# A change to a kernel

A Trainium2 kernel in Tile. Each change is traced through the code before it is run; then its result is given, and at the end why.

## The inputs

From the reference program:

~~~python
D_MODEL = 1024
BATCH = 1
SEQ = 256
DEPTH = 1
D_MIX = D_MODEL
D_POOL = D_MIX // 2
D_ATTN = D_MIX - D_POOL
POOL_WINDOWS = (2, 4, 8, 16)
N_POOL_GROUPS = len(POOL_WINDOWS)
POOL_GROUP_DIM = D_POOL // N_POOL_GROUPS
HEAD_DIM = 64
N_HEADS = D_ATTN // HEAD_DIM
DILATION_PAIRS = ((128, 1), (512, 4), (2048, 16))
Q_BLOCK = 128
D_PROJ_IN = D_POOL + 3 * D_ATTN
D_FF = 2816
N_MOD = 9
EPS = 1e-6
kernel_name = "hybrid_pool_dilated_attn_macaron_block"
_drawn_inputs = setup_inputs
def setup_inputs(seed: int = 0) -> dict:
    key = jax.random.key(seed)
    ks = jax.random.split(key, 20)
    f32 = jnp.float32
    L, D = DEPTH, D_MODEL
    def nrm(k, shape, fan_in, mult=1.0):
        return jax.random.normal(k, shape, f32) * (mult * fan_in ** -0.5)
    def gain(k, shape):
        return 1.0 + 0.05 * jax.random.normal(k, shape, f32)
    return {
        "x": jax.random.normal(ks[0], (BATCH, SEQ, D), f32),
        "c": jax.random.normal(ks[1], (BATCH, D), f32),
        "w_ada": nrm(ks[2], (L, D, N_MOD * D), D, 0.5),
        "b_ada": 0.02 * jax.random.normal(ks[3], (L, N_MOD * D), f32),
        "g_ffn1": gain(ks[4], (L, D)),
        "w1_gate": nrm(ks[5], (L, D, D_FF), D),
        "w1_up": nrm(ks[6], (L, D, D_FF), D),
        "w1_down": nrm(ks[7], (L, D_FF, D), D_FF),
        "g_mix": gain(ks[8], (L, D)),
        "w_in": nrm(ks[9], (L, D, D_PROJ_IN), D),
        "w_pool": nrm(ks[10], (L, N_POOL_GROUPS, POOL_GROUP_DIM, POOL_GROUP_DIM), POOL_GROUP_DIM),
        "pool_scale": gain(ks[11], (L, D_POOL)),
        "w_out": nrm(ks[12], (L, D_MIX, D), D_MIX),
        "g_ffn2": gain(ks[13], (L, D)),
        "w2_gate": nrm(ks[14], (L, D, D_FF), D),
        "w2_up": nrm(ks[15], (L, D, D_FF), D),
        "w2_down": nrm(ks[16], (L, D_FF, D), D_FF),
        "g_final": gain(ks[17], (D,)),
    }
def setup_inputs(seed=0):
    import zlib
    import numpy as np
    out = dict(_drawn_inputs(seed))
    spreads = {}
    factors = {'b_ada': 2.884, 'g_ffn1': 7.643, 'g_mix': 5.079, 'pool_scale': 5.448, 'g_ffn2': 7.552}
    for name, (base, spread) in spreads.items():
        noise = np.random.default_rng([zlib.crc32(name.encode()), seed]).standard_normal(out[name].shape)
        drawn = base * np.exp(spread * noise) if base else spread * noise
        out[name] = jnp.asarray(drawn.astype(out[name].dtype))
    for name, factor in factors.items():
        out[name] = (out[name] * factor).astype(out[name].dtype)
    return out
~~~

## The kernel

This version passes the check below.

~~~python
from contextlib import ExitStack
import numpy as np
import concourse.bass as bass
import concourse.tile as tile
from concourse import mybir
from concourse.bass import ts
from concourse.masks import make_identity
from concourse._compat import with_exitstack
F32 = mybir.dt.float32
F32R = mybir.dt.float32r
AF = mybir.ActivationFunctionType
ALU = mybir.AluOpType
AX = mybir.AxisListType
P = 128
S = 256
NT = S // P
D = 1024
KD = D // P
DFF = 2816
NCH = DFF // 256
NMOD = 9
HEADS = 8
DH = 64
WINDOWS = (2, 4, 8, 16)
EPS = 1e-6
SH1, SC1, GT1, SH2, SC2, GT2, SH3, SC3, GT3 = range(NMOD)
LEAD = 4
HOLD = 4
AHEAD = 5
URGENT = 400
TURN = 2
T2 = 3
WOUT = (2, 0, 1, 3)
ADA = -100
RAW = 4
PARTS = 11
def plan():
    def pairs(m):
        return [("ada", (m * KD + 2 * i, m * KD + 2 * i + 1)) for i in range(KD // 2)]
    def both(sc, sh):
        return [("ada", (sc * KD + j, sh * KD + j)) for j in range(KD)]
    def ffn(f, first):
        units = []
        for ci in range(first, NCH):
            units += [("gu", (f, ci, 0)), ("gu", (f, ci, 1))]
            if 0 < ci < NCH - HOLD + 1:
                units.append(("down", (f, ci - 1)))
        return units + [("down", (f, ci)) for ci in range(NCH - HOLD, NCH)]
    def weave(main, extra, start, stop):
        out, done = [], 0
        for i, u in enumerate(main):
            out.append(u)
            upto = min(max(i + 1 - start, 0), stop - start) * len(extra) // (stop - start)
            out += extra[done:upto]
            done = max(done, upto)
        return out
    order = []
    lead, third = both(SC1, SH1), both(SC3, SH3)
    for j in range(KD):
        order += [lead[j], ("lead", (0, j))]
    f1 = ffn(0, LEAD)
    f1 = f1[:2] + [("down", (0, ci)) for ci in range(LEAD - 1)] + f1[2:]
    order += weave(f1, pairs(GT1) + both(SC2, SH2) + pairs(GT2), 2, len(f1) - 4)
    mix = [("win", (ci, h)) for ci in (1, 2, 3, 0) for h in range(2)] + [("wout", i) for i in WOUT]
    order += weave(mix, third, 4, 10)
    f2 = ffn(1, 0)
    order += weave(f2, pairs(GT3), 8, len(f2) - 8)
    return order
def pack(inp):
    def f(name):
        return np.asarray(inp[name])
    adaT = f("w_ada")[0].T.reshape(NMOD * KD, P, D)
    gu, down = [], []
    for i in (1, 2):
        g = f(f"w{i}_gate")[0].reshape(KD, P, NCH, 256)
        u = f(f"w{i}_up")[0].reshape(KD, P, NCH, 256)
        gu.append(np.stack([g, u], axis=3))
        down.append(f(f"w{i}_down")[0].reshape(NCH, 2, P, D))
    win = f("w_in")[0].reshape(2, 4, P, 4, 512)
    wout = f("w_out")[0].reshape(4, 2, P, D)
    order = plan()
    w = np.empty((len(order), P, 2048), np.float32)
    for i, (kind, a) in enumerate(order):
        if kind == "ada":
            w[i].reshape(P, 2, D)[:] = adaT[list(a)].transpose(1, 0, 2)
        elif kind == "lead":
            w[i].reshape(P, LEAD, 2, 256)[:] = gu[a[0]][a[1], :, :LEAD]
        elif kind == "gu":
            w[i].reshape(P, 4, 2, 256)[:] = gu[a[0]][4 * a[2]:4 * a[2] + 4, :, a[1]].transpose(1, 0, 2, 3)
        elif kind == "down":
            w[i].reshape(P, 2, D)[:] = down[a[0]][a[1]].transpose(1, 0, 2)
        elif kind == "win":
            w[i].reshape(P, 4, 512)[:] = win[a[1], :, :, a[0]].transpose(1, 0, 2)
        else:
            w[i].reshape(P, 2, D)[:] = wout[a].transpose(1, 0, 2)
    vec = np.concatenate([
        f("b_ada")[0].reshape(NMOD * KD, P).T,
        f("g_ffn1")[0].reshape(KD, P).T,
        f("g_mix")[0].reshape(KD, P).T,
        f("g_ffn2")[0].reshape(KD, P).T,
        f("pool_scale")[0].reshape(4, P).T,
    ], axis=1)
    x = f("x")[0].reshape(NT, P, D).transpose(1, 0, 2).reshape(P, NT * D)
    wpool = f("w_pool")[0].transpose(1, 0, 2).reshape(P, 4 * P)
    return {
        "w": w, "vec": np.ascontiguousarray(vec), "x": np.ascontiguousarray(x),
        "c": np.ascontiguousarray(f("c")), "gf": np.ascontiguousarray(f("g_final")).reshape(1, D),
        "wpool": np.ascontiguousarray(wpool), "band": band(), "bias": bias_table(),
    }
def band():
    t = np.arange(S)
    out = np.zeros((P, 4, 2 * P + 16), np.float32)
    for g, win in enumerate(WINDOWS):
        cnt = np.minimum(t + 1, win).astype(np.float64)
        d = t[None, :] - t[:, None]
        b = np.where((d >= 0) & (d < win), 1.0 / cnt[None, :], 0.0) - (d == 0)
        out[:, g, :P + 16] = b[:P, :P + 16]
        out[:, g, P + 16:] = b[P:, P:]
    return out
def bias_table():
    d = P + np.arange(P)[:, None] - np.arange(S)[None, :]
    cnt = (d <= 128).astype(int) + (d % 4 == 0) + (d % 16 == 0)
    ok = (d >= 0) & (cnt > 0)
    out = np.empty((P, HEADS, S), np.float32)
    for h in range(HEADS):
        slope = 2.0 ** -(8.0 * (h + 1) / HEADS)
        out[:, h] = np.where(ok, slope * d - np.log(np.maximum(cnt, 1)), 1e30)
    return out.reshape(P, HEADS * S)
@with_exitstack
def block_kernel(ctx, tc, w, vec, x, c, gf, wpool, bandd, biasd, out):
    nc = tc.nc
    order = plan()
    const = ctx.enter_context(tc.tile_pool(name="const", bufs=1))
    rawp = ctx.enter_context(tc.tile_pool(name="rawp", bufs=RAW))
    hip = ctx.enter_context(tc.tile_pool(name="hip", bufs=PARTS))
    lop = ctx.enter_context(tc.tile_pool(name="lop", bufs=PARTS))
    npool = ctx.enter_context(tc.tile_pool(name="npool", bufs=3))
    work = ctx.enter_context(tc.tile_pool(name="work", bufs=2))
    dram = ctx.enter_context(tc.tile_pool(name="dram", bufs=1, space=bass.MemoryType.DRAM))
    accp = ctx.enter_context(tc.tile_pool(name="accp", bufs=4, space=bass.MemoryType.PSUM))
    psp = ctx.enter_context(tc.tile_pool(name="psp", bufs=4, space=bass.MemoryType.PSUM))
    mm = nc.tensor.matmul
    urgent = lambda: tc.high_priority(offset=URGENT)
    ffn1_pool = tc.tile_pool(name="ffn1", bufs=1, reuse_waits="tile")
    fp = [ffn1_pool.__enter__()]
    h = const.tile([P, NT * D], F32, name="h")
    crow = work.tile([P, D], F32, name="crow", tag="gt", bufs=1)[0:1, :]
    vecs = const.tile([P, vec.shape[1]], F32, name="vecs")
    nc.sync.dma_start(h[:, 0:D], x[:, 0:D])
    nc.scalar.dma_start(crow, c)
    nc.sync.dma_start(h[:, D:2 * D], x[:, D:2 * D])
    nc.scalar.dma_start(vecs, vec)
    G1, PS = NMOD * KD, NMOD * KD + 3 * KD
    mod = const.tile([P, NMOD * KD], F32, name="mod")
    acol = const.tile([P, 3 * KD], F32, name="acol")
    ident = const.tile([P, P], F32, name="ident")
    make_identity(nc, ident)
    gains = const.tile([P, 3 * KD], F32, name="gains")
    mhalf = const.tile([P, 1], F32, name="mhalf")
    nc.gpsimd.memset(mhalf, -0.5)
    deps = const.tile([P, 1], F32, name="deps")
    nc.gpsimd.memset(deps, D * EPS)
    ones = const.tile([1, P], F32, name="ones")
    nc.vector.memset(ones, 1.0)
    cb = const.tile([P, D], F32, name="cb")
    pos = [0]
    ready = {}
    done_mod = set()
    place = {u: i for i, u in enumerate(order)}
    def fetch():
        i = pos[0]
        pos[0] += 1
        kind, a = order[i]
        raw = rawp.tile([P, 2048], F32, name=f"raw{i}", tag="raw")
        nc.sync.dma_start(raw, w[i])
        if kind == "ada":
            with tc.high_priority(offset=ADA if i >= 2 * KD else 0):
              for s, m in enumerate(a):
                nc.vector.tensor_tensor_reduce(
                    raw[:, ts(s, D)], raw[:, ts(s, D)], cb, 1.0, vecs[:, m:m + 1], ALU.mult, ALU.add, mod[:, m:m + 1])
                done_mod.add(m)
            return
        his, los = [], []
        for s in range(2):
            hi = hip.tile([P, 1024], F32R, name=f"hi{i}_{s}", tag="hi")
            lo = lop.tile([P, 1024], F32R, name=f"lo{i}_{s}", tag="lo")
            n = 1024 // (2 if i == 1 else 1)
            for o in range(0, 1024, n):
                src = raw[:, s * 1024 + o:s * 1024 + o + n]
                nc.scalar.copy(hi[:, o:o + n], src)
                nc.vector.tensor_tensor(lo[:, o:o + n], src, hi[:, o:o + n].bitcast(F32), ALU.subtract)
            his.append(hi)
            los.append(lo)
        ready[(kind, a)] = (his, los)
    def cols(halves, i):
        return halves[i // 2][:, ts(i % 2, 512)]
    def want(kind, a):
        i = place[(kind, a)]
        n = sum(1 for k, _ in order[i + 1:pos[0]] if k != "ada") if pos[0] > i else -1
        while pos[0] < len(order) and n < AHEAD:
            n += order[pos[0]][0] != "ada"
            fetch()
        return ready[(kind, a)]
    def split(hi_ap, lo_ap, src):
        nc.scalar.copy(hi_ap, src)
        nc.vector.tensor_tensor(lo_ap, src, hi_ap.bitcast(F32), ALU.subtract)
    def rstd(t, tag):
        ss = work.tile([P, 2], F32, name=f"ss{tag}", tag="ss")
        for b in range(2):
            sq = work.tile([P, 512], F32, name=f"sq{tag}{b}", tag="t2", bufs=T2)
            nc.scalar.activation(sq, h[:, t * D + b * 512:t * D + b * 512 + 512], AF.Square, accum_out=ss[:, b:b + 1])
            if b == 0:
                nc.gpsimd.tensor_tensor(ss[:, 0:1], ss[:, 0:1], deps, ALU.add)
        v = work.tile([P, 1], F32, name=f"v{tag}", tag="v")
        nc.gpsimd.tensor_tensor(v, ss[:, 0:1], ss[:, 1:2], ALU.add)
        r = work.tile([P, 1], F32, name=f"r{tag}", tag="r")
        nc.gpsimd.tensor_tensor(r, v, mhalf, ALU.pow)
        return r
    def turn(src, name):
        pt = psp.tile([P, 4, P], F32, name=name, tag="ps")
        for i in range(4):
            nc.tensor.transpose(pt[:, i, :], src[:, ts(i, P)], ident)
        return pt
    def new_n(tag):
        return (npool.tile([P, KD, P], F32R, name=f"nh{tag}", tag="nh"),
                npool.tile([P, KD, P], F32R, name=f"nl{tag}", tag="nl"))
    def norm_rows(t, tag):
        r = rstd(t, tag)
        xs = []
        for b in range(2):
            xs.append(work.tile([P, 512], F32, name=f"xs{tag}{b}", tag="t2", bufs=T2))
            nc.scalar.activation(xs[b], h[:, t * D + b * 512:t * D + b * 512 + 512], AF.Copy, scale=r)
        return xs
    def norm_mod(xs, which, shm, tag):
        nh, nl = new_n(tag)
        for b in range(2):
            pt = turn(xs[b], f"xt{tag}{b}")
            with urgent():
                n32 = work.tile([P, 4, P], F32, name=f"n32{tag}{b}", tag="t2", bufs=T2)
                for i in range(4):
                    j = 4 * b + i
                    a, s = acol[:, which * KD + j:which * KD + j + 1], mod[:, shm * KD + j:shm * KD + j + 1]
                    if b == 0:
                        nc.scalar.activation(n32[:, i, :], pt[:, i, :], AF.Identity, bias=s, scale=a)
                    else:
                        nc.vector.tensor_scalar(n32[:, i, :], pt[:, i, :], a, s, ALU.mult, ALU.add)
                split(nh[:, 4 * b:4 * b + 4, :], nl[:, 4 * b:4 * b + 4, :], n32)
        return nh, nl
    def scale_cols(which, scm, lo=0, hi=KD):
        assert all(m * KD + j in done_mod for j in range(lo, hi) for m in (scm, scm - 1))
        nc.vector.scalar_tensor_tensor(
            acol[:, which * KD + lo:which * KD + hi], mod[:, scm * KD + lo:scm * KD + hi], 1.0,
            gains[:, which * KD + lo:which * KD + hi], ALU.add, ALU.mult)
    def gate_rows(gtm, factor):
        assert all(gtm * KD + j in done_mod for j in range(KD))
        pt = psp.tile([KD, P], F32, name=f"gp{gtm}", tag="ps")
        nc.tensor.transpose(pt, mod[:, ts(gtm, KD)], ident)
        sb = work.tile([KD, P], F32, name=f"gs{gtm}", tag="gs", bufs=1)
        nc.scalar.activation(sb, pt, AF.Copy, scale=factor)
        d = dram.tile([KD, P], F32, name=f"gd{gtm}", tag=f"gd{gtm}")
        nc.scalar.dma_start(d, sb)
        g = work.tile([P, D], F32, name=f"gt{gtm}", tag="gt", bufs=1)
        nc.scalar.dma_start(g, d.rearrange("(o a) b -> o (a b)", o=1).to_broadcast([P, D]))
        return g
    def residual(t, accs, g, tag):
        for b in range(2):
            tmp = work.tile([P, 512], F32, name=f"res{tag}{t}{b}", tag="t2", bufs=T2)
            nc.vector.tensor_tensor(tmp, accs[b], g[:, ts(b, 512)], ALU.mult)
            hs = h[:, t * D + b * 512:t * D + b * 512 + 512]
            nc.vector.tensor_tensor(hs, hs, tmp, ALU.add)
    def gemm(ps, nh, nl, k, whi, wlo, first, last):
        mm(ps, nh[:, k, :], whi, start=first, stop=False)
        mm(ps, nl[:, k, :], whi, start=False, stop=False)
        mm(ps, nh[:, k, :], wlo, start=False, stop=last)
    def ffn_chunk(f, ci, n, t, between={}):
        ps = psp.tile([P, 512], F32, name=f"gu{f}_{ci}_{t}", tag="ps")
        for hf in range(2):
            hi, lo = want("gu", (f, ci, hf))
            for k in range(4):
                if 4 * hf + k in between:
                    between[4 * hf + k]()
                gemm(ps, n[t][0], n[t][1], 4 * hf + k, cols(hi, k), cols(lo, k),
                     hf == 0 and k == 0, hf == 1 and k == 3)
        return ps
    def swiglu(f, ci, t, ps, pr=None):
        with urgent():
            sg = fp[0].tile([P, 256], F32, name=f"sg{f}_{ci}_{t}", tag="sg", bufs=2)
            nc.scalar.activation(sg, ps[:, 0:256], AF.Silu)
            if pr is None:
                pr = fp[0].tile([P, 256], F32, name=f"pr{f}_{ci}_{t}", tag="pr", bufs=4)
            nc.vector.tensor_tensor(pr, sg, ps[:, 256:512], ALU.mult)
        return pr
    def hidden_t(f, ci, t, pr):
        pt = psp.tile([P, 2, P], F32, name=f"ht{f}_{ci}_{t}", tag="ps")
        for i in range(2):
            nc.tensor.transpose(pt[:, i, :], pr[:, ts(i, P)], ident)
        hh = fp[0].tile([P, 2, P], F32R, name=f"hh{f}_{ci}_{t}", tag="hh", bufs=8)
        hl = fp[0].tile([P, 2, P], F32R, name=f"hl{f}_{ci}_{t}", tag="hl", bufs=8)
        with urgent():
            split(hh, hl, pt)
        return hh, hl
    def down(f, ci, t, hid, accs, banks=(0, 1)):
        hi, lo = want("down", (f, ci))
        hh, hl = hid
        for k in range(2):
            first, last = ci == 0 and k == 0, ci == NCH - 1 and k == 1
            for (a, ww, st, sp) in ((hh, hi, first, False), (hl, hi, False, False), (hh, lo, False, last)):
                for b in banks:
                    mm(accs[b], a[:, k, :], cols(ww, 2 * k + b), start=st, stop=sp)
    def new_acc(tag):
        return [[accp.tile([P, 512], F32, name=f"acc{tag}{t}{b}", tag="acc") for b in range(2)] for t in range(NT)]
    def ffn_rest(f, ci0, n, prev, accs, finish, gate):
        hid = {}
        for ci in range(ci0, NCH):
            ps0 = ffn_chunk(f, ci, n, 0)
            pr0 = swiglu(f, ci, 0, ps0)
            hid[ci - 1] = [hidden_t(f, ci - 1, t, prev[t]) for t in range(NT)]
            ps1 = ffn_chunk(f, ci, n, 1)
            pr1 = swiglu(f, ci, 1, ps1)
            if ci - 1 < NCH - HOLD:
                for t in range(NT):
                    down(f, ci - 1, t, hid[ci - 1][t], accs[t])
            prev = [pr0, pr1]
            if ci == NCH - 2:
                gate()
        last = range(NCH - HOLD, NCH)
        for ci in last[:-1]:
            down(f, ci, 0, hid[ci][0], accs[0])
        hid[NCH - 1] = [hidden_t(f, NCH - 1, t, prev[t]) for t in range(NT)]
        down(f, NCH - 1, 0, hid[NCH - 1][0], accs[0])
        after = finish(0)
        for banks in ((0, 1),) if f == 0 else ((0,), (1,)):
            for ci in last:
                if after and ci == last[TURN]:
                    after()
                down(f, ci, 1, hid[ci][1], accs[1], banks)
    for b in range(2):
        pc = psp.tile([P, 512], F32, name=f"pc{b}", tag="ps")
        mm(pc, ones, crow[:, ts(b, 512)], start=True, stop=True)
        nc.scalar.activation(cb[:, ts(b, 512)], pc, AF.Silu)
    xT = [fp[0].tile([P, 4, S], F32, name=f"xT{b}", tag="prl", bufs=2) for b in range(2)]
    xs, rs = [], []
    for t in range(NT):
        xs.append(hip.tile([P, D], F32, name=f"xs{t}", tag="hi"))
        v = work.tile([P, 1], F32, name=f"vx{t}", tag="v")
        ht = h[:, ts(t, D)]
        nc.vector.tensor_tensor_reduce(xs[t], ht, ht, 1.0, D * EPS, ALU.mult, ALU.add, v)
        rs.append(work.tile([P, 1], F32, name=f"rx{t}", tag="r"))
        nc.gpsimd.tensor_tensor(rs[t], v, mhalf, ALU.pow)
    for t in range(NT):
        nc.vector.tensor_scalar(xs[t], h[:, ts(t, D)], rs[t], None, ALU.mult)
        for b in range(2):
            pt = turn(xs[t][:, ts(b, 512)], f"xt{t}{b}")
            nc.scalar.copy(xT[b][:, :, ts(t, P)], pt)
    nc.vector.tensor_scalar(gains, vecs[:, G1:PS], float(D) ** 0.5, None, ALU.mult)
    n1 = [new_n(f"a{t}") for t in range(NT)]
    lead = [[(psp if t else accp).tile([P, 512], F32, name=f"ld{t}{ci}", tag="ps" if t else "acc")
             for t in range(NT)] for ci in range(LEAD)]
    for j in range(KD):
        hi, lo = want("lead", (0, j))
        with urgent():
            scale_cols(0, SC1, j, j + 1)
            n32 = work.tile([P, S], F32, name=f"n32a{j}", tag="t2", bufs=T2)
            nc.scalar.activation(n32, xT[j // 4][:, j % 4, :], AF.Identity, bias=mod[:, SH1 * KD + j:SH1 * KD + j + 1],
                                 scale=acol[:, j:j + 1])
            for t in range(NT):
                nh, nl = n1[t]
                split(nh[:, j, :], nl[:, j, :], n32[:, ts(t, P)])
        passes = ((0, hi), (1, hi), (0, lo))
        items = [(ci, t) for ci in range(LEAD) for t in range(NT)]
        if j < KD - 1:
            steps = [(p, it) for p in range(3) for it in items]
        else:
            steps = [(p, it) for it in items for p in range(3)]
        for p, (ci, t) in steps:
            a, ww = passes[p]
            mm(lead[ci][t], n1[t][a][:, j, :], cols(ww, ci), start=j == 0 and p == 0, stop=j == KD - 1 and p == 2)
    prl = [fp[0].tile([P, 4, 256], F32, name=f"prl{b}", tag="prl", bufs=2) for b in range(2)]
    prs = [[swiglu(0, ci, t, lead[ci][t], prl[ci // 2][:, 2 * (ci % 2) + t, :]) for t in range(NT)]
           for ci in range(LEAD)]
    nm = {}
    def finish1(t):
        with urgent():
            if t == 0:
                scale_cols(1, SC2)
            residual(t, acc[t], nm["g"], "a")
            xs = norm_rows(t, f"b{t}")
        return lambda: nm.update({t: norm_mod(xs, 1, SH2, f"b{t}")})
    ps40 = ffn_chunk(0, LEAD, n1, 0)
    pr40 = swiglu(0, LEAD, 0, ps40)
    hids = [[hidden_t(0, ci, t, prs[ci][t]) for t in range(NT)] for ci in range(2)]
    ps41 = ffn_chunk(0, LEAD, n1, 1)
    pr41 = swiglu(0, LEAD, 1, ps41)
    acc = new_acc("f0")
    for ci in range(LEAD):
        if ci > 1:
            hids.append([hidden_t(0, ci, t, prs[ci][t]) for t in range(NT)])
        for t in range(NT):
            down(0, ci, t, hids[ci][t], acc[t])
    ffn_rest(0, LEAD + 1, n1, [pr40, pr41], acc, finish1, lambda: nm.update(g=gate_rows(GT1, 0.5)))
    ffn1_pool.__exit__(None, None, None)
    mix_pool = tc.tile_pool(name="mix", bufs=1, reuse_waits="tile")
    xp = mix_pool.__enter__()
    def zchunk(ci, t, scale=1.0, between={}):
        ps = accp.tile([P, 512], F32, name=f"zp{ci}{t}", tag="acc")
        for hf in range(2):
            hi, lo = want("win", (ci, hf))
            for k in range(4):
                if 4 * hf + k in between:
                    between[4 * hf + k]()
                gemm(ps, nm[t][0], nm[t][1], 4 * hf + k, cols(hi, k), cols(lo, k),
                     hf == 0 and k == 0, hf == 1 and k == 3)
        z = xp.tile([P, 512], F32, name=f"z{ci}{t}", tag="z", bufs=4)
        with urgent():
            nc.scalar.activation(z, ps, AF.Copy, scale=scale)
        return z
    qT = xp.tile([P, 4, S], F32, name="qT")
    kT = xp.tile([P, 4, S], F32, name="kT")
    probs = {}
    def scores(hd):
        hp, o = hd // 2, (hd % 2) * DH
        ps = psp.tile([P, 384], F32, name=f"sc{hd}", tag="ps")
        mm(ps[:, 0:P], qT[o:o + DH, hp, 0:P], kT[o:o + DH, hp, 0:P], start=True, stop=True)
        mm(ps[:, P:3 * P], qT[o:o + DH, hp, P:S], kT[o:o + DH, hp, :], start=True, stop=True)
        with urgent():
            if hd % 2 == 0:
                scores.bias = xp.tile([P, 2 * S], F32, name=f"bias{hd}", tag="bias", bufs=4)
                nc.scalar.dma_start(scores.bias, biasd[:, hd * S:hd * S + 2 * S])
            bias = scores.bias[:, ts(hd % 2, S)]
            p = xp.tile([P, 384], F32, name=f"p{hd}", tag="p", bufs=3)
            mx = work.tile([P, 2], F32, name=f"mx{hd}", tag="mx", bufs=4)
            den = work.tile([P, 2], F32, name=f"den{hd}", tag="den", bufs=4)
            rec = work.tile([P, 2], F32, name=f"rec{hd}", tag="rec", bufs=4)
            for t, sl in ((0, slice(0, P)), (1, slice(P, 3 * P))):
                nc.vector.tensor_tensor_reduce(p[:, sl], ps[:, sl], bias[:, P:S] if t == 0 else bias, 1.0, 3e38,
                                               ALU.add, ALU.min, mx[:, t:t + 1])
                nc.scalar.activation(p[:, sl], p[:, sl], AF.Exp, bias=mx[:, t:t + 1], scale=-1.0,
                                     accum_out=den[:, t:t + 1])
            nc.vector.reciprocal(rec, den)
            for t, sl in ((0, slice(0, P)), (1, slice(P, 3 * P))):
                nc.vector.tensor_scalar(p[:, sl], p[:, sl], rec[:, t:t + 1], None, ALU.mult)
        probs[hd] = p
    def heads_out(hp, v, y):
        pts = []
        for hd in (2 * hp, 2 * hp + 1):
            pt = psp.tile([P, 3, P], F32, name=f"pt{hd}", tag="ps")
            for i in range(3):
                nc.tensor.transpose(pt[:, i, :], probs[hd][:, ts(i, P)], ident)
            sb = xp.tile([P, 384], F32, name=f"pts{hd}", tag="pts", bufs=2)
            with urgent():
                nc.scalar.copy(sb, pt.rearrange("p a b -> p (a b)"))
            pts.append(sb)
        ps = psp.tile([P, S], F32, name=f"yt{hp}", tag="ps")
        for e in range(2):
            hd = 2 * hp + e
            o = slice(e * DH, e * DH + DH)
            mm(ps[o, :], v[0][:, ts(hd, DH)], pts[e][:, 0:S], start=True, stop=False)
            mm(ps[o, P:S], v[1][:, ts(hd, DH)], pts[e][:, S:384], start=False, stop=True)
        with urgent():
            for t in range(NT):
                split(y[t][0][:, 4 + hp, :], y[t][1][:, 4 + hp, :], ps[:, ts(t, P)])
    def pool_group(g, u, y):
        bands = xp.tile([P, 2 * P + 16], F32, name=f"bands{g}", tag="bands", bufs=4)
        nc.scalar.dma_start(bands, bandd[:, g])
        wp = xp.tile([P, P], F32, name=f"wp{g}", tag="wp", bufs=4)
        nc.scalar.dma_start(wp, wpool[:, ts(g, P)])
        ps = psp.tile([P, S], F32, name=f"po{g}", tag="ps")
        mm(ps[:, 0:P], u[0][:, ts(g, P)], bands[:, 0:P], start=True, stop=True)
        mm(ps[:, P:S], u[1][:, ts(g, P)], bands[:, P + 16:], start=True, stop=False)
        mm(ps[:, P:P + 16], u[0][:, ts(g, P)], bands[:, P:P + 16], start=False, stop=True)
        pl = xp.tile([P, S], F32, name=f"pl{g}", tag="pl", bufs=1)
        with urgent():
            nc.scalar.copy(pl, ps)
        p2 = psp.tile([P, S], F32, name=f"pw{g}", tag="ps")
        mm(p2, wp, pl, start=True, stop=True)
        with urgent():
            sc = vecs[:, PS + g:PS + g + 1]
            for t in range(NT):
                yh, yl = y[t]
                nc.scalar.activation(yh[:, g, :], p2[:, ts(t, P)], AF.Copy, scale=sc)
                nc.vector.scalar_tensor_tensor(yl[:, g, :], p2[:, ts(t, P)], sc, yh[:, g, :].bitcast(F32),
                                               ALU.mult, ALU.subtract)
    after = finish1(1)
    QS = -DH ** -0.5
    y = [new_n(f"y{t}") for t in range(NT)]
    z = {}
    def turn_heads(name, dst, t):
        def go():
            pt = turn(z[name], f"t{name}")
            with urgent():
                nc.scalar.copy(dst[:, :, ts(t, P)], pt)
        return go
    z["q0"] = zchunk(1, 0, QS)
    z["k0"] = zchunk(2, 0, 1.0, {1: after, 3: turn_heads("q0", qT, 0)})
    z["q1"] = zchunk(1, 1, QS, {3: turn_heads("k0", kT, 0)})
    z["k1"] = zchunk(2, 1, 1.0, {3: turn_heads("q1", qT, 1)})
    sc = [lambda hd=hd: scores(hd) for hd in range(HEADS)]
    ho = [lambda hp=hp: heads_out(hp, (z["v0"], z["v1"]), y) for hp in range(HEADS // 2)]
    z["v0"] = zchunk(3, 0, 1.0, {3: turn_heads("k1", kT, 1), 5: sc[0], 7: sc[1]})
    z["v1"] = zchunk(3, 1, 1.0, {1: sc[2]})
    z["u0"] = zchunk(0, 0, 1.0, {1: ho[0], 2: sc[3], 3: sc[4], 7: ho[1]})
    sc[5]()
    z["u1"] = zchunk(0, 1, 1.0, {0: sc[6], 4: ho[2], 5: sc[7]})
    for g in range(4):
        pool_group(g, (z["u0"], z["u1"]), y)
    ho[3]()
    acc2 = new_acc("m")
    def wout(t, banks, after=None):
        for n, i in enumerate(WOUT):
            if after and n == TURN:
                after()
            hi, lo = want("wout", i)
            yh, yl = y[t]
            for kk in range(2):
                k = 2 * i + kk
                for (a, ww, st, sp) in ((yh, hi, n + kk == 0, False), (yl, hi, False, False),
                                        (yh, lo, False, n == 3 and kk == 1)):
                    for b in banks:
                        mm(acc2[t][b], a[:, k, :], cols(ww, 2 * kk + b), start=st, stop=sp)
    n3 = {}
    def finish2(t):
        with urgent():
            if t == 0:
                scale_cols(2, SC3)
            residual(t, acc2[t], nm["g2"], "m")
            xs = norm_rows(t, f"c{t}")
        return lambda: n3.update({t: norm_mod(xs, 2, SH3, f"c{t}")})
    nm["g2"] = gate_rows(GT2, 1.0)
    wout(0, (0, 1))
    after = finish2(0)
    wout(1, (0, 1), after)
    mix_pool.__exit__(None, None, None)
    ffn2_pool = tc.tile_pool(name="ffn2", bufs=1, reuse_waits="tile")
    fp[0] = ffn2_pool.__enter__()
    after = finish2(1)
    ps00 = ffn_chunk(1, 0, n3, 0)
    pr00 = swiglu(1, 0, 0, ps00)
    ps10 = ffn_chunk(1, 1, n3, 0, {1: after})
    pr10 = swiglu(1, 1, 0, ps10)
    ps01 = ffn_chunk(1, 0, n3, 1)
    pr01 = swiglu(1, 0, 1, ps01)
    acc3 = new_acc("f1")
    hid = [hidden_t(1, 0, 0, pr00)]
    ps11 = ffn_chunk(1, 1, n3, 1)
    pr11 = swiglu(1, 1, 1, ps11)
    hid.append(hidden_t(1, 0, 1, pr01))
    for t in range(NT):
        down(1, 0, t, hid[t], acc3[t])
    gfb = fp[0].tile([P, D], F32, name="gfb")
    nc.scalar.dma_start(gfb, gf.to_broadcast([P, D]))
    nc.scalar.mul(gfb, gfb, float(D) ** 0.5)
    def finish3(t):
        with urgent():
            residual(t, acc3[t], nm["g3"], "f")
            r = rstd(t, f"o{t}")
            o = fp[0].tile([P, D], F32, name=f"o{t}", tag="o", bufs=2)
            for b in range(2):
                sl = ts(b, 512)
                nc.vector.tensor_tensor(o[:, sl], h[:, t * D + b * 512:t * D + b * 512 + 512], gfb[:, sl], ALU.mult)
            nc.vector.tensor_scalar(o[:, 0:512], o[:, 0:512], r, None, ALU.mult)
            nc.sync.dma_start(out[t * P:(t + 1) * P, 0:512], o[:, 0:512])
            nc.scalar.activation(o[:, 512:D], o[:, 512:D], AF.Copy, scale=r)
            nc.scalar.dma_start(out[t * P:(t + 1) * P, 512:D], o[:, 512:D])
    ffn_rest(1, 2, n3, [pr10, pr11], acc3, finish3, lambda: nm.update(g3=gate_rows(GT3, 0.5)))
    finish3(1)
    ffn2_pool.__exit__(None, None, None)
_INS = ["w", "vec", "x", "c", "gf", "wpool", "band", "bias"]
_OUTS = [((S, D), "float32")]
def kernel(**inputs):
    import concourse.bacc as _bacc
    from concourse.bass_utils import run_bass_kernel_spmd as _run
    packed = pack(inputs)
    nc = _bacc.Bacc("TRN2", target_bir_lowering=False, num_devices=1)
    arrays, args = {}, []
    for name in _INS:
        a = np.ascontiguousarray(packed[name])
        arrays[f"in_{name}_dram"] = a
        args.append(nc.dram_tensor(f"in_{name}_dram", a.shape, mybir.dt.from_np(a.dtype), kind="ExternalInput").ap())
    for i, (shape, dtype) in enumerate(_OUTS):
        dt = mybir.dt.from_np(np.dtype(dtype))
        args.append(nc.dram_tensor(f"out_{i}_dram", shape, dt, kind="ExternalOutput").ap())
    with tile.TileContext(nc) as tc:
        block_kernel(tc, *args)
    r = _run(nc, [arrays], core_ids=[0])
    return np.asarray(r.results[0]["out_0_dram"]).reshape(1, S, D)
~~~

## The check

Each version is built for the chip and then run in the instruction-level simulator with its race detector on. The run must end, and the outputs must be finite and agree with the reference within bounds. A version can fail by a data race, a semaphore race, a deadlock, NaN or inf, wrong values, a read of memory that it has not written, or a refusal by the build. The simulator fills memory that was never written with NaN and refuses most reads of bytes that still belong to an earlier tile. Tile gives a tile its slot at its first write; tiles of one tag take their slots in the order in which the code first writes them, while other ready work may be reordered; a deadlock over slots is found when the kernel is built.

## Change 1, to the kernel above

~~~diff
--- before.py
+++ after.py
@@ -551,16 +551,30 @@
     nc.scalar.mul(gfb, gfb, float(D) ** 0.5)
     def finish3(t):
         with urgent():
-            residual(t, acc3[t], nm["g3"], "f")
-            r = rstd(t, f"o{t}")
             o = fp[0].tile([P, D], F32, name=f"o{t}", tag="o", bufs=2)
-            for b in range(2):
-                sl = ts(b, 512)
-                nc.vector.tensor_tensor(o[:, sl], h[:, t * D + b * 512:t * D + b * 512 + 512], gfb[:, sl], ALU.mult)
-            nc.vector.tensor_scalar(o[:, 0:512], o[:, 0:512], r, None, ALU.mult)
-            nc.sync.dma_start(out[t * P:(t + 1) * P, 0:512], o[:, 0:512])
-            nc.scalar.activation(o[:, 512:D], o[:, 512:D], AF.Copy, scale=r)
-            nc.scalar.dma_start(out[t * P:(t + 1) * P, 512:D], o[:, 512:D])
+            ss = work.tile([P, 4], F32, name=f"sso{t}", tag="sso", bufs=1)
+            ht, g = h[:, ts(t, D)], nm["g3"]
+            for part in (((0, 512),), ((512, 768), (768, D))):
+                acc_b = acc3[t][part[0][0] // 512]
+                for a, b in part:
+                    nc.vector.tensor_tensor(o[:, a:b], acc_b[:, a % 512:(b - 1) % 512 + 1], g[:, a:b], ALU.mult)
+                for a, b in part:
+                    nc.vector.tensor_tensor(ht[:, a:b], ht[:, a:b], o[:, a:b], ALU.add)
+                for a, b in part:
+                    sq = work.tile([P, 512], F32, name=f"sqo{t}{a}", tag="t2", bufs=T2)
+                    n = (0, 512, 768).index(a)
+                    nc.scalar.activation(sq[:, 0:b - a], ht[:, a:b], AF.Square, accum_out=ss[:, n:n + 1])
+                for a, b in part:
+                    nc.vector.tensor_tensor(o[:, a:b], ht[:, a:b], gfb[:, a:b], ALU.mult)
+            nc.vector.tensor_scalar(ss[:, 3:4], ss[:, 0:1], ss[:, 1:2], D * EPS, ALU.add, ALU.add)
+            v = work.tile([P, 1], F32, name=f"vo{t}", tag="v")
+            nc.vector.tensor_tensor(v, ss[:, 2:3], ss[:, 3:4], ALU.add)
+            r = work.tile([P, 1], F32, name=f"ro{t}", tag="r")
+            nc.gpsimd.tensor_tensor(r, v, mhalf, ALU.pow)
+            nc.vector.tensor_scalar(o[:, 0:576], o[:, 0:576], r, None, ALU.mult)
+            nc.sync.dma_start(out[t * P:(t + 1) * P, 0:576], o[:, 0:576])
+            nc.scalar.activation(o[:, 576:D], o[:, 576:D], AF.Copy, scale=r)
+            nc.scalar.dma_start(out[t * P:(t + 1) * P, 576:D], o[:, 576:D])
     ffn_rest(1, 2, n3, [pr10, pr11], acc3, finish3, lambda: nm.update(g3=gate_rows(GT3, 0.5)))
     finish3(1)
     ffn2_pool.__exit__(None, None, None)
~~~

### Trace

1. Diff in order, all inside `finish3(t)`:
   - `residual` and `rstd` calls are gone, and with them two `res` tiles and two `sq` tiles of tag `t2`, plus a tag `ss` tile.
   - `o` (tag `o`, bufs=2) is now written first with the gated PSUM product.
   - New `ss` [P,4], tag `sso`, bufs=1, in `work`.
   - Parts `(0,512)`, then `(512,768)` and `(768,1024)`: gate product, residual add, Square with `accum_out`, gain product.
   - `ss[:, 3:4]`, `v` and `r` form the reciprocal root.
   - The output is cut at 576 instead of 512, in scaling and in DMA.

2. Slices of the accumulator. For `a,b = 0,512`: `acc3[t][0]`, columns 0 to 511%512+1 = 512. For 512,768: `part[0][0] // 512` = 1, columns 0 to 767%512+1 = 256. For 768,1024: still bank tile 1, columns 256 to 1023%512+1 = 512. Widths 512, 256 and 256 match `o[:, a:b]` and `g[:, a:b]`. Every column of D is covered once.

3. Is the arithmetic the same? Before: `tmp = acc*g`, `h += tmp`. Now `o = acc*g`, `ht += o`, with `ht = h[:, ts(t, D)]`, the same columns t*1024 to t*1024+1023. Then Square reads the updated `ht`, and `o` is overwritten with `ht*gfb`. The product in `o` has its only reader, the `ALU.add`, before that overwrite in program order. For part 2 both adds come before both gain products. The tile dependencies carry the read-after-write and write-after-read pairs, including the Vector-to-Vector ones that the engine's queue alone would not make safe, since Tile issues its own semaphores.

4. Statistics columns. `n = (0, 512, 768).index(a)` gives 0, 1, 2. Column 3 = (ss0 + ss1) + D*EPS, with D*EPS = 0.001024. `v` = ss2 + ss3. All four columns are written before being read: three by `accum_out`, one by `tensor_scalar`. Was an initial clear of the accumulator columns needed? The unchanged `rstd` writes `ss[:, b:b+1]` the same way into a fresh tile, and the Trainium skill on activation tables describes this output as a sum of the instruction's own results along the free dimension. No old content enters. `r = v^-0.5` and `gfb` carries sqrt(D), so the result is h*g/sqrt(mean+EPS). EPS is added exactly once.

5. Operand legality. `tensor_scalar(ss3, ss0, ss1, D*EPS, add, add)` mixes a [P,1] pointer scalar with an immediate. The Trainium skill on DVE scalar operands treats an immediate as fp32 whatever the other scalar's dtype; both are fp32 here. Output column 3 does not alias inputs 0 and 1. The Vector gate product has one PSUM input and one SBUF input. Adds use two SBUF inputs, both starting at partition 0. GpSimd touches only `v`, `mhalf` and `r`, all SBUF. The immediate needs no stored constant tile.

6. Slots. `sso` bufs=1: the t=1 tile's first write, the Square into column 0, waits for t=0's readers, which are `tensor_scalar` and the `v` add. Those depend on acc3[0], g3 and h, none of which needs a t=1 result. No cycle arises. Tag `t2` with 3 buffers: three `sqo` tiles per call, each released once its Square is done, as nothing reads it. The first three follow earlier `t2` users from norms already complete in dependency order. Tag `v`: the only reader is the pow. Tag `r`: two buffers, two users. `o`: two buffers, two tiles, no reuse.

7. PSUM traffic. `ffn_rest` for f=1 runs t=1 with banks `(0,)` and then `(1,)`. In `finish3(1)` the part-1 Vector read of acc3[1][0] can overlap matmuls into acc3[1][1]. These are separate one-bank tiles. The two reads of acc3[1][1] wait for its last matmul (`lo` pass at ci=10, k=1). Both readers are on Vector, so no second engine reads the bank. For t=0, acc3[0] is complete before `finish(0)` in trace order. Is g3 available? `gate()` runs at ci == NCH-2, earlier than `finish`; tag `gt` is rewritten only then and `nm["g3"]` names it. `gfb` is scaled before `ffn_rest`.

8. Boundary 576. `o[:, 0:576] *= r` on Vector spans the whole first part and 64 columns of the 512:768 piece. `o[:, 576:D]` on Scalar takes the rest: 448 columns. Its input comes from Vector gain products ending at 768 and 1024, so it needs a cross-engine wait through the shared tile `o`; overlap of 576:1024 with 512:768 is a plain region overlap. The two scalings are disjoint. Stores are `out[..., 0:576]` and `576:D`, disjoint in DRAM, each sourced from the matching columns after its scaling. The Sync DMA no longer covers bytes written by Scalar. Each DMA keeps 128 partitions with contiguous rows of 2304 and 1792 bytes.

9. Space, bytes per partition with 32-byte rounding.
   - const: 8192+416+288+96+512+96+32+32+512+4096 = 14272.
   - rawp 32768; hip and lop 45056 each; npool 24576.
   - work before: 4096+64+6144+64+64+512+384 = 11328; with `sso` 11360.
   - Base: 173088 after the change.
   - mix: z 8192, qT and kT 8192, bias 8192, p 4608, pts 3072, bands 4352, wp 2048, pl 1024 = 39680. Peak 212768.
   - ffn2: 2048+4096+16384+4096+8192 = 34816, peak 207904.
   
   The limit is about 212,800, so only some tens of bytes remain, 32 fewer than before. Does something else sit in that remainder? Any allocation outside the printed pools is not shown; the growth is one 32-byte unit. This is the tightest number in the change.

10. Names. `sqo{t}{a}`, `vo{t}`, `ro{t}` and `sso{t}` appear once each, as `rstd` is no longer called with tag `o`. `rstd`, `residual` and `deps` still serve the other norms. Local `g`, `a`, `b`, `v`, `r` shadow nothing read later in the function. `finish3` still returns None, so `if after and ...` stays false.

11. Weighing. Values, slices, banks and slot order hold on every schedule. The riskiest new access is Scalar's scaling of `o[:, 576:D]`, which straddles the Vector pieces; it is closed by the dependency on both `nc.vector.tensor_tensor(o[:, a:b], ht[:, a:b], gfb[:, a:b], ALU.mult)` lines. The remaining risk is the 32-byte growth against a small margin, which the byte sum says fits. The forecast is a pass.

Verdict before the run: it passes the check (chance of passing: 90 in 100).

### Result

The version passed the check.

## Why change 1 passed

A near version read memory that it had not written, or went out of bounds:

~~~text
RuntimeError: Attempt to read data for sbuf tensor sso0_4041 (id: 763) accessed memory that's uninitialized
~~~

From that version to this one:

~~~diff
--- before.py
+++ after.py
@@ -563,5 +563,5 @@
                 for a, b in part:
                     sq = work.tile([P, 512], F32, name=f"sqo{t}{a}", tag="t2", bufs=T2)
-                    n = (a + 256) // 512 + a // 768
+                    n = (0, 512, 768).index(a)
                     nc.scalar.activation(sq[:, 0:b - a], ht[:, a:b], AF.Square, accum_out=ss[:, n:n + 1])
                 for a, b in part:
~~~

The easiest place to break is the bookkeeping of the four columns of `ss`. Three `accum_out` writes must land in columns 0, 1 and 2. Column 3 is then formed by `tensor_scalar(ss[:, 3:4], ss[:, 0:1], ss[:, 1:2], D * EPS, ALU.add, ALU.add)`, and `v` adds `ss[:, 2:3]` and `ss[:, 3:4]`.

`n = (0, 512, 768).index(a)` gives 0, 1, 2, so every column has a writer before its first read.

The near version used `(a + 256) // 512 + a // 768`. For a = 0 it gives 0, for a = 512 it gives 1 + 0 = 1, and for a = 768 it gives 2 + 1 = 3. The third sum of squares went to column 3, where `tensor_scalar` then overwrote it, and column 2 had no writer. The message names `sso0_4041`, the tile of t = 0, as uninitialized. The read is likely the `ss[:, 2:3]` operand of the `v` add, the only read of column 2; the message does not name the instruction.

The rule that memory must be written before it is read comes from the check and the message. The column map comes from the code.

The rest holds through tile dependencies: `o` carries the gated product only until the residual add has read it, and the Scalar scaling from 576 on waits for both gain products it overlaps.

On a chip. No chip run of this version is shown, and a pass in the simulator leaves that open.

The trace in hindsight. The forecast was right. Step 4 decided it: it computed the indices 0, 1, 2 and matched each to a reader.

False steps:
- Step 6, "Tag `r`: two buffers, two users": the tag serves eight tiles, `rx0`, `rx1`, the `b`, `c` and `o` pairs; two arise in `finish3`.
- Step 7, "tag `gt` is rewritten only then": `crow` and the GT1 and GT2 gates also write it; the GT3 write is the last.
- Step 8, "no longer covers bytes written by Scalar": the old Sync store of 0:512 covered only bytes scaled on Vector.

None carried the verdict. The pass settles the space doubt of step 9, whose sum of 212768 recounts correctly; step 9 itself raised the allocations outside the printed pools and left them open. It also settles, in the simulator only, the scalar-plus-immediate form of step 5.

To carry over. When partial sums go to computed columns of one small tile, evaluate the index for every trip and match each column read later to its own writer, checking that no later instruction overwrites a sum not yet read.
